# A change to a kernel

A Trainium2 kernel in raw Bass. Each change is traced through the code before it is run; then its result is given, and at the end why.

## The inputs

From the reference program:

~~~python
D_MODEL = 1024
BATCH = 1
SEQ = 256
DEPTH = 2
GRID_W = 64
CTX_LEN = 256
FNET_GROUPS = 4
FNET_CH = 64
D_FNET = FNET_GROUPS * FNET_CH
MLA_HEADS = 6
MLA_Q_RANK = 256
MLA_KV_RANK = 128
MLA_NOPE = 64
MLA_ROPE = 32
MLA_QK = MLA_NOPE + MLA_ROPE
MLA_V = 64
SWA_HEADS = 6
SWA_KV_HEADS = 2
SWA_HEAD_DIM = 64
WINDOW = 128
BLOCK = 128
Q_BLOCK = 128
D_MIX = D_FNET + MLA_HEADS * MLA_V + SWA_HEADS * SWA_HEAD_DIM
IN_SIZES = (D_FNET, MLA_Q_RANK, MLA_KV_RANK, MLA_ROPE,
            SWA_HEADS * SWA_HEAD_DIM, SWA_KV_HEADS * SWA_HEAD_DIM, SWA_KV_HEADS * SWA_HEAD_DIM)
D_IN = sum(IN_SIZES)
IN_SPLITS = tuple(int(v) for v in np.cumsum(IN_SIZES)[:-1])
N_EXPERTS = 16
N_EXPERT_GROUPS = 4
EXPERTS_PER_GROUP = N_EXPERTS // N_EXPERT_GROUPS
TOP_K = 2
D_EXPERT = 512
ROPE_THETA = 10000.0
EPS = 1e-6
kernel_name = "hybrid_dit_fnet_mla_swa_moe"
~~~

The reference program's inputs, by name, type and shape:

~~~text
x: float32 [1, 256, 1024]
c: float32 [1, 1024]
ctx: float32 [1, 256, 1024]
c_ctx: float32 [1024]
ada_w: float32 [2, 1024, 6144]
ada_b: float32 [2, 6144]
norm1_g: float32 [2, 1024]
norm2_g: float32 [2, 1024]
w_in: float32 [2, 1024, 1312]
fnet_w: float32 [2, 4, 64, 64]
mla_cq_g: float32 [2, 256]
mla_ckv_g: float32 [2, 128]
mla_w_uq: float32 [2, 256, 576]
mla_w_uk: float32 [2, 128, 384]
mla_w_uv: float32 [2, 128, 384]
mla_q_g: float32 [2, 96]
mla_k_g: float32 [2, 96]
swa_q_g: float32 [2, 64]
swa_k_g: float32 [2, 64]
swa_sink: float32 [2, 6]
w_out: float32 [2, 1024, 1024]
router_w: float32 [1024, 16]
router_b: float32 [16]
exp_w_gate: float32 [2, 16, 1024, 512]
exp_w_up: float32 [2, 16, 1024, 512]
exp_w_down: float32 [2, 16, 512, 1024]
~~~

## The kernel

This version passes the check below. Parts that the changes do not touch are left out, as marked.

~~~python
from contextlib import ExitStack
import concourse.bass as bass
from concourse import mybir
F32 = mybir.dt.float32
F32R = mybir.dt.float32r
BF16 = mybir.dt.bfloat16
F16 = mybir.dt.float16
I32 = mybir.dt.int32
ALU = mybir.AluOpType
ACT = mybir.ActivationFunctionType
AX = mybir.AxisListType
P = 128
D = 1024
KT = D // P
# ... lines 15 to 19 left out
NH, QKD, HD, KVH = 6, 96, 64, 2
# ... lines 21 to 37 left out
CONST_W = 2001
N_SMALL = 14
B_ID, B_MASK, B_TRI, B_ONE = 0, 128, 640, 768
CONST_B = 896
G_CQ, G_CKV, G_MQ, G_MK, G_SQ, G_SK, G_W = 0, 256, 384, 480, 576, 640, 704
class Stage:
    def __init__(self, sem, items=()):
        self.sem = sem
# ... lines 46 to 71 left out
def build(nc, x, c, ctx, c_ctx, ada_w, ada_b, norm1_g, norm2_g, w_in, fnet_w, mla_cq_g, mla_ckv_g,
          mla_w_uq, mla_w_uk, mla_w_uv, mla_q_g, mla_k_g, swa_q_g, swa_k_g, swa_sink, w_out, router_w,
          router_b, exp_w_gate, exp_w_up, exp_w_down, consts, consts_b, out):
    es = ExitStack()
    def sem(name):
        return es.enter_context(nc.semaphore(name))
# ... lines 78 to 85 left out
    cst = sb("cst", [P, CONST_W])
    cstb = sb("cstb", [P, CONST_B], BF16)
# ... lines 88 to 93 left out
    rwf = sb("rwf", [P, KT, NE])
    rw = sb("rw", [P, KT, 2, NE], F32R)
    rb = sb("rb", [P, NE])
# ... lines 97 to 102 left out
    KIB = 1024
# ... lines 104 to 106 left out
    def at(name, off, shape, dt=F32):
        return nc.alloc_sbuf_tensor_at(name, shape, dt, offset=r_base + off)
    xs = at("xs", 0, [P, NTILES, D])
    gb = at("gb", 16 * KIB, [P, 2, D])
    xn = at("xn", 24 * KIB, [P, 2, D])
    hg = at("hg", 24 * KIB, [P, 2, D])
    s_act = at("s_act", 32 * KIB, [P, 512])
    a_act = at("a_act", 34 * KIB, [P, 512])
    at_hi = at("at_hi", 36 * KIB, [P, 4, P], F32R)
    at_lo = at("at_lo", 38 * KIB, [P, 4, P], F32R)
    yb = at("yb", 40 * KIB, [P, 2, D])
    otmp = at("otmp", 40 * KIB, [P, 2, CHUNK])
    junk = at("junk", 44 * KIB, [P, D])
    gain2 = at("gain2", 32 * KIB, [P, D])
    hgt_hi = at("hgt_hi", 48 * KIB, [P, 2, KT, P], F32R)
    hgt_lo = at("hgt_lo", 56 * KIB, [P, 2, KT, P], F32R)
    ab = at("ab", 48 * KIB, [P, 2, 2, D])
    yy = at("yy", 48 * KIB, [P, 2, 2, D])
    rt_off = 64 * KIB
# ... lines 126 to 137 left out
    pair = at("pair", 34 * KIB, [P, 16, 4, 4])
    pair2 = at("pair2", 35 * KIB, [P, 16, 4, 4])
# ... lines 140 to 147 left out
    gres = rt("gres", [P, 4, NE])
    posm = rt("posm", [P, 4, NE], F16, 2)
    posf = rt("posf", [P, 4, NE])
    iota16 = rt("iota16", [P, P], F16, 2)
    pay = rt("pay", [P, 4, NE, 8], BF16, 2)
    oh = at("oh", 32 * KIB, [P, 2, 4, P], BF16)
    info = rt("info", [P, NE, 8])
    tokf = rt("tokf", [P, NE])
    oobf = rt("oobf", [P, NE])
    gate_s = rt("gate_s", [P, NE])
    idxg = rt("idxg", [P, NE], I32)
    idxs = rt("idxs", [P, NE], I32)
    cur_g = rt("cur_g", [P, 2], I32)
    cur_s = rt("cur_s", [P, 2], I32)
    most = rt("most", [P, 1], I32)
    info_o = rt("info_o", [P, 8])
    calc_o = rt("calc_o", [P, 4])
    idx_o = rt("idx_o", [P, 2], I32)
    tick = rt("tick", [P, 1])
    c_raw = at("c_raw", 64 * KIB, [P, KT, 2])
    c_act = at("c_act", 64 * KIB + 64, [P, KT, 2])
    comb = at("comb", 64 * KIB + 128, [4, P])
# ... lines 170 to 176 stand in the diff
    sq = at("sq", o, [P, 2 * NH * QKD]); o += 2 * NH * QKD * 4
    cn0 = at("cn0", o, [P, 384])
    o += 384 * 4
    ct0 = at("ct0", o, [P, 3, P]); o += 384 * 4
    kdup = at("kdup", o, [P, 2, 2, HD]); o += 256 * 4
    qt_m = at("qt_m", o, [QKD, NH, 256]); o += NH * 256 * 4
    qt_s = at("qt_s", o, [P, 3, 256]); o += 3 * 256 * 4
    kt_m = at("kt_m", o, [QKD, NH, 512]); o += NH * 512 * 4
    kt_s = at("kt_s", o, [P, KVH, 512]); o += KVH * 512 * 4
    qk = [qk0, at("qk1", o, [P, 2 * NH, QKD])]
    cn = [cn0, at("cn1", o + 4608, [P, 384])]
    ct = [ct0, at("ct1", o + 6144, [P, 3, P])]
    pb = at("pb", o, [P, 2, 512]); o += 1024 * 4
    ptb = at("ptb", o, [P, 2, 4, 256]); o += 2048 * 4
    fab = at("fab", o - 4096, [P, 2, 2, 256])
    turn_tmp = at("turn_tmp", o - 4096, [P, 512])
    mx = at("mx", o, [P, 2]); o += 32
    nb = at("nb", o, [P, 2]); o += 32
    sm = at("sm", o, [P, 2]); o += 32
    esk = at("esk", o, [P, 2]); o += 32
    assert o <= REGION, o
    ada_d = nc.dram_tensor("ada_rows", (2, DEPTH * 6 * D), F32).ap()
    h2_d = nc.dram_tensor("h2_rows", (NTILES * P, D), F32).ap()
    y_d = nc.dram_tensor("y_rows", (NTILES * P * 2, D), F32).ap()
    x_d = nc.dram_tensor("x_rows", (SEQ, D), F32).ap()
    identf = cst[:, C_ID:C_ID + P]
    identb = cstb[:, B_ID:B_ID + P]
    dft = cst[:, C_DFT:C_DFT + 1024].rearrange("p (k n) -> p k n", k=2)
    chan = cst[:, C_CHAN:C_CHAN + 256].rearrange("p (s n) -> p s n", s=2)
    rope = cst[:, C_ROPE:C_ROPE + 384].rearrange("p (t n) -> p t n", t=2)
# ... lines 207 to 212 stand in the diff
    setup_dve, setup_act = sem("setup_dve"), sem("setup_act")
    dve_chain, act_chain, pool_chain = sem("dve_chain"), sem("act_chain"), sem("pool_chain")
    ada_copied, ada_comb, ada_row = sem("ada_copied"), sem("ada_comb"), sem("ada_row")
    ada_bias_in = sem("ada_bias_in")
    ada_stored = [sem(f"ada_stored{i}") for i in range(ROWS)]
    ab_in, gb_in = sem("ab_in"), sem("gb_in")
    norms = [(l, w) for l in L for w in (1, 2)]
    def norm_bank(l, w):
        return 4 if (l, w) == (0, 1) else 0
    def norm_tiles(l, w):
        return [2, 3, 0, 1] if w == 1 else out_tiles(l)
    tile_items = [(l, w, t) for l, w in norms for t in norm_tiles(l, w)]
    ab_ready = Stage(sem("ab_ready"), norms)
    sumsq = Stage(sem("sumsq"), tile_items)
    mean_ready = Stage(sem("mean_ready"), tile_items)
    rstd_ready = Stage(sem("rstd_ready"), tile_items)
    h_scaled = Stage(sem("h_scaled"), tile_items)
    h_ready = Stage(sem("h_ready"), tile_items)
    ht_full = Stage(sem("ht_full"), tile_items)
    ht_hi = Stage(sem("ht_hi"), tile_items)
    ht_split = Stage(sem("ht_split"), tile_items)
# ... lines 234 to 264 left out
        Stage(sem(n), units) for n in ("s_full", "nb_ready", "exp_done", "p_norm", "pt_full", "pt_copied"))
# ... lines 266 to 285 left out
        sem(n) for n in ("lg_full", "aff_ready", "msk_ready", "pos_full", "info_full", "idx_ready"))
# ... lines 287 to 290 left out
        sem(n) for n in ("silu_done", "a_ready", "ta_full", "at_hi_done", "at_split"))
    y_ready, tg_full, hgt_hi_done, hgt_split, cur_g_ready, cur_s_ready = (
        sem(n) for n in ("y_ready", "tg_full", "hgt_hi_done", "hgt_split", "cur_g_ready", "cur_s_ready"))
# ... lines 294 to 297 left out
    x_stored = sem("x_stored")
    def layer_sems(name):
        return [sem(f"{name}_{l}") for l in L]
    v_turn, v_oh, v_info, v_idx, v_step, v_gathered, v_scattered = (layer_sems(n) for n in (
        "v_turn", "v_oh", "v_info", "v_idx", "v_step", "v_gathered", "v_scattered"))
    v_rows_full, v_rows_hi, v_rows_lo, v_silu, v_act, v_act_full, v_act_hi, v_act_lo, v_y = (layer_sems(n) for n in (
        "v_rows_full", "v_rows_hi", "v_rows_lo", "v_silu", "v_act", "v_act_full", "v_act_hi", "v_act_lo", "v_y"))
    v_landed = [[sem(f"v_landed{j}_{l}") for j in range(SPL)] for l in L]
    v_hi, v_lo, v_used, v_shift = (layer_sems(n) for n in ("v_hi", "v_lo", "v_used", "v_shift"))
    def more_rounds(l):
        return len(out_tiles(l)) * P // SLOTS - 1
    def overflow(eng, l, one_round, each=None):
        eng.wait_ge(idx_ready, 2 * l + 2)
        biggest = eng.value_load(most[0:1, 0:1], min_val=0, max_val=NTILES * P)
        with eng.If(biggest > SLOTS):
            with eng.Fori(0, more_rounds(l)) as c:
                if each is not None:
                    each(c)
                with eng.Fori(0, NE) as e:
                    n = c * NE + e
                    eng.wait_ge(v_turn[l], n + 1)
                    if each is not None:
# ... lines 320 to 326 stand in the diff
            n[0] += 1
            ins.then_inc(s, 1)
            eng.wait_ge(s, n[0])
        return link
    def load_unit(sp, u, src, i=None, width=512):
        if u >= RAW:
            sp.wait_ge(w_lo, plus(u - RAW + 1, 12, i))
        sp.dma_start(raw[u % RAW][:, :, 0:width], src).then_inc(w_landed[u % RAW], 16)
    def split_hi(act, u, i=None, width=512):
        act.wait_ge(w_landed[u % RAW], plus(16 * (u // RAW + 1), 48, i))
        if u >= SPL:
            act.wait_ge(w_used, plus(u - SPL + 1, 12, i))
        nc.scalar.activation(whi[u % SPL][:, :, 0:width], raw[u % RAW][:, :, 0:width], ACT.Copy).then_inc(w_hi, 1)
    def split_lo(dve, u, i=None, width=512):
        dve.wait_ge(w_hi, plus(u + 1, 12, i))
        nc.vector.tensor_tensor(wlo[u % SPL][:, :, 0:width], raw[u % RAW][:, :, 0:width],
                                whi[u % SPL][:, :, 0:width].bitcast(F32), ALU.subtract).then_inc(w_lo, 1)
    def await_unit(pe, u, i=None):
        pe.wait_ge(w_lo, plus(u + 1, 12, i))
    def product3(out_, hi, lo, whi_, wlo_, first, last):
        nc.tensor.matmul(out_, hi, whi_, start=first, stop=False)
        nc.tensor.matmul(out_, hi, wlo_, start=False, stop=False)
# ... lines 349 to 356 left out
    def out_src(l, ch, kh):
        return w_out[l].rearrange("(kh kk p) n -> kh p kk n", kh=2, p=P)[kh][:, :, ch * 512:(ch + 1) * 512]
    def e_src(w, l, e, part):
        we = w[l][bass.ds(e, 1)]
        if part < 2:
            return we.rearrange("e (kh kk p) n -> kh p (e kk) n", kh=2, p=P)[part]
        return we.rearrange("e (kk p) n -> p (e kk) n", p=P)[:, :, (part - 2) * 512:(part - 1) * 512]
    def after_turn(l, e):
        return u_exp(l) + 6 * e + 4
    def e_base(l, e_s):
        return u_exp(l) + (0 if e_s == 0 else 4 + 6 * (e_s - 1))
    def ada_first(eng, body):
        body(0, None)
        with eng.Fori(0, 2) as i:
            body(ADA_BODY, i)
    def ada_last(eng, body):
        body(3 * ADA_BODY, None)
    def ab_src(s, l, k):
        off = (l * 6 + k) * D
        return ada_d[s, off:off + D].partition_broadcast(P)
    def row_bc(v, l, n):
        return v[l, 0:n].partition_broadcast(P)
# ... lines 379 to 396 stand in the diff
            for ch in range(3):
                for kh in range(2):
                    load_unit(sp, u_in(l) + 2 * ch + kh, in_src(l, ch, kh), width=IN_WIDTH[ch])
            for ch in range(2):
                for kh in range(2):
                    load_unit(sp, u_out(l) + 2 * ch + kh, out_src(l, ch, kh))
            def turn(e, e_s, i, first=False):
                b = e_base(l, e_s)
                for kh in range(2):
                    load_unit(sp, b + kh, e_src(exp_w_gate, l, e, kh), i)
                n = 2
                if not first:
                    for ch in range(2):
                        load_unit(sp, b + 2 + ch, e_src(exp_w_down, l, e - 1, 2 + ch), i)
                    n = 4
                for kh in range(2):
                    load_unit(sp, b + n + kh, e_src(exp_w_up, l, e, kh), i)
            turn(0, 0, None, True)
            with sp.Fori(0, 7) as i:
                turn(i * 2 + 1, 1, i)
                turn(i * 2 + 2, 2, i)
            turn(15, 15, None)
            for ch in range(2):
                load_unit(sp, e_base(l, 16) + ch, e_src(exp_w_down, l, 15, 2 + ch))
            def one_round(e, n):
                for j in range(EXP_UNITS):
                    if j >= SPL:
                        sp.wait_ge(v_lo[l], n * EXP_UNITS + (j - SPL + 1))
                    w = (exp_w_gate, exp_w_up, exp_w_down)[j // 2]
                    sp.dma_start(raw[j % SPL][:], e_src(w, l, e, j % 2 + 2 * (j >= 4))).then_inc(v_landed[l][j % SPL], 16)
            overflow(sp, l, one_round)
    @block.tensor
    def _(pe):
        def ada(g0, i):
            for j in range(ADA_BODY):
                g = g0 + j
                if g >= 2:
                    pe.wait_ge(ada_copied, plus(g - 1, ADA_BODY, i))
                for kh in range(2):
                    u = 2 * g + kh
                    await_unit(pe, u, i)
                    for kk in range(4):
                        k = 4 * kh + kk
                        nc.tensor.matmul(ps[:, g % 2, :], c_st[:, k, :], whi[u % SPL][:, kk, :], start=k == 0, stop=False)
                        mm = nc.tensor.matmul(ps[:, g % 2, :], c_st[:, k, :], wlo[u % SPL][:, kk, :], start=False, stop=k == KT - 1)
                    mm.then_inc(w_used, 1)
# ... lines 443 to 448 stand in the diff
            nc.tensor.matmul(ps[:, 2 + g % 2, :], comb[:], rowp[0:4, g % 2, :],
                             start=True, stop=True).then_inc(ada_comb, 1)
        def norm(l, w):
            tiles = norm_tiles(l, w)
            if w == 2:
                pe.wait_ge(op_scaled.sem, op_scaled.after((l, 1, tiles[-1])))
            elif l:
                pe.wait_ge(y_ready, NE * l)
            for n, t in enumerate(tiles):
                pe.wait_ge(h_ready.sem, h_ready.after((l, w, t)))
                if n >= 2:
                    pe.wait_ge(ht_split.sem, ht_split.after((l, w, tiles[n - 2])))
                for k in range(KT):
                    mm = nc.tensor.transpose(ps[:, norm_bank(l, w) + 2 * (n % 2) + k // 4, k % 4 * P:(k % 4 + 1) * P],
                                             xn[:, n % 2, k * P:(k + 1) * P], identf)
                mm.then_inc(ht_full.sem, 1)
                if w == 2 and n:
                    logits(l, tiles[n - 1])
            if w == 2:
                logits(l, tiles[-1]).then_inc(lg_full, 1)
        def logits(l, t):
            pe.wait_ge(ht_split.sem, ht_split.after((l, 2, t)))
            for k in range(KT):
                for part in (t_hi, t_lo):
                    mm = nc.tensor.matmul(ps[:, 4, t * 2 * NE:(t + 1) * 2 * NE], part[:, k, t * P:(t + 1) * P],
                                          rw[:, k, :, :].rearrange("p a e -> p (a e)"), start=k == 0 and part is t_hi,
# ... lines 475 to 636 left out
        def route(l):
# ... lines 638 to 640 left out
            for t in range(nt + 1):
                last = min(t, nt - 1)
                for t2 in range(last + 1):
                    mm = nc.tensor.matmul(ps[:, 5, t * NE:(t + 1) * NE], cstb[:, (B_TRI if t2 == t else B_ONE):][:, 0:P],
# ... lines 645 to 684 left out
        def experts(l):
# ... lines 686 to 710 left out
            def one_round(e, n):
# ... lines 712 to 717 left out
                pe.wait_ge(v_gathered[l], n * 16 + 16)
                for k in range(KT):
                    mm = nc.tensor.transpose(ps[:, k // 4, k % 4 * P:(k % 4 + 1) * P], hg[:, 0, k * P:(k + 1) * P], identf)
                mm.then_inc(v_rows_full[l], 1)
                pe.wait_ge(v_rows_lo[l], n + 1)
                for j in range(4):
                    pe.wait_ge(v_lo[l], n * EXP_UNITS + (j + 1))
                    for kk in range(4):
                        k = 4 * (j % 2) + kk
                        mm = product3(ps[:, 2 + j // 2, :], hgt_hi[:, 0, k, :], hgt_lo[:, 0, k, :],
                                      whi[j % SPL][:, kk, :], wlo[j % SPL][:, kk, :], k == 0, k == KT - 1)
                    mm.then_inc(v_used[l], 1)
                pe.wait_ge(v_act[l], n + 1)
                for k in range(4):
                    mm = nc.tensor.transpose(ps[:, 4, k * P:(k + 1) * P], a_act[:, k * P:(k + 1) * P], identf)
                mm.then_inc(v_act_full[l], 1)
                pe.wait_ge(v_act_lo[l], n + 1)
                for j in range(4, EXP_UNITS):
                    pe.wait_ge(v_lo[l], n * EXP_UNITS + (j + 1))
                    for k in range(4):
                        mm = product3(ps[:, 1 + j, :], at_hi[:, k, :], at_lo[:, k, :],
# ... lines 739 to 748 stand in the diff
            if l:
                norm(l, 1)
            in_proj(l)
            channel_mix(l)
            for s in [1, 0]:
                for part in (prep_first, prep_last):
                    for t in (2 * s, 2 * s + 1):
                        part(l, t)
                if s in jobs(l):
                    fourier(l, s)
                    attend(l, s)
            out_proj(l)
            norm(l, 2)
            route(l)
            experts(l)
    @block.scalar
    def _(act):
        link = make_chain(act, act_chain)
        def ada(g0, i):
            for j in range(ADA_BODY):
                g = g0 + j
                for kh in range(2):
                    split_hi(act, 2 * g + kh, i)
                if g:
                    copy_rows(g - 1, i)
        def copy_rows(g, i):
            act.wait_ge(w_used, plus(2 * g + 2, 12, i))
# ... lines 776 to 786 stand in the diff
                act.wait_ge(x_in, 32)
            for n, t in enumerate(tiles):
                if w == 2:
                    act.wait_ge(x_upd.sem, x_upd.after((l, 1, t)))
                elif l:
                    act.wait_ge(x_fin.sem, x_fin.after((l - 1, t)))
                if n:
                    act.wait_ge(sumsq.sem, sumsq.after((l, w, tiles[n - 1])))
                nc.scalar.activation(junk[:], xs[:, t, :], ACT.Square, accum_out=ss[:, t:t + 1]).then_inc(sumsq.sem, 1)
            if w == 2:
                act.wait_ge(w_used, u_out(l) + OUT_UNITS)
            for t in tiles:
                act.wait_ge(ht_full.sem, ht_full.after((l, w, t)))
                b = norm_bank(l, w) + 2 * (tiles.index(t) % 2)
                nc.scalar.activation(t_hi[:, :, t * P:(t + 1) * P],
                                     ps[:, b:b + 2, :].rearrange("p b (k t) -> p (b k) t", t=P), ACT.Copy).then_inc(ht_hi.sem, 1)
        def in_proj(l):
            if l:
                act.wait_ge(x_stored, 32)
            for ch in range(3):
                for kh in range(2):
                    split_hi(act, u_in(l) + 2 * ch + kh, width=IN_WIDTH[ch])
# ... lines 809 to 815 left out
        def evacuate(l, ch):
            n = IN_WIDTH[ch]
            for t in in_tiles(l, ch):
                if t >= XT:
                    await_p(act, l, ch, t)
                    nc.scalar.activation(pr[:, t, ch * 512:ch * 512 + n], ps[:, (4 if ch % 2 == 0 else 0) + t, 0:n],
                                         ACT.Copy).then_inc(p_act.sem, 1)
# ... lines 823 to 825 left out
        def copy(out_, in_):
            return nc.scalar.activation(out_, in_, ACT.Copy)
        def square(out_, in_, **kw):
            return nc.scalar.activation(out_, in_, ACT.Square, **kw)
        def prep_squares(l, t):
# ... lines 831 to 834 left out
            else:
                act.wait_ge(setup_dve, 3)
# ... lines 837 to 843 left out
        def prep_heads(l, t):
# ... lines 845 to 852 left out
            if q:
                for n in range(2):
                    b = take((l, t, f"q{n}"))
                    src = ps[:, b, 0:288]
                    square(sq[:, n * 288:(n + 1) * 288], src)
                    copy(qk[par][:, 3 * n:3 * n + 3, :], src.rearrange("p (h d) -> p h d", d=QKD)).then_inc(ring_free.sem, 1)
# ... lines 859 to 863 left out
            src = ps[:, b, 0:384].rearrange("p (h d) -> p h d", d=HD)
            square(sqk[:, :, 0:HD], src).then_inc(qk_squares.sem, 1)
            copy(qk[par][:, NH:2 * NH, 0:HD], src).then_inc(ring_free.sem, 1)
# ... lines 867 to 872 left out
        def prep_turned(l, t):
# ... lines 874 to 876 left out
            for what, dst, at_ in (("tq", qt_m, cols), ("tk", kt_m, keys)):
                if what == "tq" and not q:
                    continue
                for n in range(2):
                    b = take((l, t, f"{what}{n}"))
                    h1 = min(4 * n + 4, NH)
                    copy(dst[:, 4 * n:h1, at_], ps[0:QKD, b, 0:(h1 - 4 * n) * P].rearrange("p (h t) -> p h t", t=P)).then_inc(ring_free.sem, 1)
# ... lines 884 to 888 left out
        def fourier(l, s):
            for ch in range(2):
                b = take((l, s, f"f{ch}"))
                nc.scalar.activation(fab[:, ch, :, :].rearrange("p a t -> p (a t)"), ps[:, b, :], ACT.Copy).then_inc(ring_free.sem, 1)
            b = take((l, s, "fy"))
            src = ps[:, b, :].rearrange("p (c t) -> p c t", c=2)
            nc.scalar.activation(t_hi[:, 0:2, s * 256:(s + 1) * 256], src, ACT.Copy).then_inc(fmix_hi.sem, 1)
            nc.scalar.activation(fab[:, 0, :, :], src, ACT.Copy).then_inc(ring_free.sem, 1)
        def attend(l, s):
# ... lines 898 to 915 left out
            def copy_probs(n):
# ... lines 917 to 921 left out
                nc.scalar.activation(ptb[:, h % 2, 0:nk, q * P:(q + 1) * P],
                                     ps[:, 6 + unit_pos[u] % 2, 0:nk * P].rearrange("p (k t) -> p k t", t=P),
                                     ACT.Copy).then_inc(pt_copied.sem, 1)
            def mixed(h):
# ... lines 926 to 928 left out
                nc.scalar.activation(t_hi[r:r + 64, row // P, s * 256:(s + 1) * 256], ps[r:r + 64, 2 + h % 2, 0:256], ACT.Copy).then_inc(mix_hi.sem, 1)
# ... lines 930 to 945 left out
        def experts(l):
            def rows_hi(e, par, i):
# ... lines 948 to 950 left out
                nc.scalar.activation(hgt_hi[:, par, :, :], ps[:, 0:2, :].rearrange("p b (k t) -> p (b k) t", t=P),
                                     ACT.Copy).then_inc(hgt_hi_done, 1)
            def act_hi(e, i):
                act.wait_ge(ta_full, plus(l * NE + e + 1, 2, i))
                act.wait_ge(w_used, plus(after_turn(l, e) - 2, 12, i))
                nc.scalar.activation(at_hi[:], ps[:, 4, :].rearrange("p (k t) -> p k t", t=P), ACT.Copy).then_inc(at_hi_done, 1)
# ... lines 957 to 961 left out
            def gated(e, par, b, i, ei):
# ... lines 963 to 965 left out
                for ch in range(2):
                    y = nc.scalar.activation(yb[:, par, ch * 512:(ch + 1) * 512], ps[:, 5 + ch, :], ACT.Copy,
# ... lines 968 to 995 left out
            gated(NE - 1, 1, b, None, NE - 1)
            def one_round(e, n):
                def hi(j):
                    act.wait_ge(v_landed[l][j % SPL], n * 32 + (16 + 16 * (j // SPL)))
                    if j >= SPL:
                        act.wait_ge(v_used[l], n * EXP_UNITS + (j - SPL + 1))
                    nc.scalar.activation(whi[j % SPL][:], raw[j % SPL][:], ACT.Copy).then_inc(v_hi[l], 1)
                for j in range(SPL):
                    hi(j)
                act.wait_ge(v_rows_full[l], n + 1)
                nc.scalar.activation(hgt_hi[:, 0, :, :], ps[:, 0:2, :].rearrange("p b (k t) -> p (b k) t", t=P),
                                     ACT.Copy).then_inc(v_rows_hi[l], 1)
                act.wait_ge(v_used[l], n * EXP_UNITS + 2)
                nc.scalar.activation(s_act[:], ps[:, 2, :], ACT.Silu).then_inc(v_silu[l], 1)
                for j in range(SPL, EXP_UNITS):
                    hi(j)
                act.wait_ge(v_act_full[l], n + 1)
                nc.scalar.activation(at_hi[:], ps[:, 4, :].rearrange("p (k t) -> p k t", t=P), ACT.Copy).then_inc(v_act_hi[l], 1)
                act.wait_ge(v_used[l], n * EXP_UNITS + EXP_UNITS)
                for ch in range(2):
                    y = nc.scalar.activation(yb[:, 0, ch * 512:(ch + 1) * 512], ps[:, 5 + ch, :], ACT.Copy, scale=calc_o[:, 2:3])
# ... lines 1017 to 1022 stand in the diff
        for l in L:
            if l:
                norm(l, 1)
            in_proj(l)
            act.wait_ge(ring_full.sem, ring_full.after((l, "m")))
            nc.scalar.activation(mch[:].rearrange("p a b n -> p (a b n)"), ps[:, ring_pos[(l, "m")] % 3, :], ACT.Copy).then_inc(ring_free.sem, 1)
            for s in [1, 0]:
                for part in (prep_squares, prep_root, prep_heads, prep_head_root, prep_turned):
                    for t in (2 * s, 2 * s + 1):
                        part(l, t)
                if s in jobs(l):
                    fourier(l, s)
                    attend(l, s)
            out_proj(l)
            norm(l, 2)
            route(l)
            experts(l)
    @block.vector
    def _(dve):
        link = make_chain(dve, dve_chain)
        v = nc.vector
# ... lines 1044 to 1052 stand in the diff
                g = g0 + j
                for kh in range(2):
                    split_lo(dve, 2 * g + kh, i)
                if g >= 2:
                    take_row(g - 2, i)
        def take_row(g, i):
            dve.wait_ge(ada_comb, plus(g + 1, ADA_BODY, i))
            if g >= ROWS:
                dve.wait_ge(ada_stored[g % ROWS], plus(16 * (g // ROWS), 16 * ADA_BODY // ROWS, i))
            v.tensor_copy(row2[:, g % ROWS, :], ps[0:2, 2 + g % 2, :]).then_inc(ada_row, 1)
        def norm(l, w):
            tiles = norm_tiles(l, w)
            dve.wait_ge(ab_in, 80 * (ab_ready.after((l, w))))
            for s in range(2):
                r = v.scalar_tensor_tensor(out=ab[:, s, 0, :], in0=ab[:, s, 0, :], scalar=1.0, in1=gb[:, 0, :] if w == 1 else gain2[:],
                                           op0=ALU.add, op1=ALU.mult)
            r.then_inc(ab_ready.sem, 1)
            dve.wait_ge(ab_ready.sem, ab_ready.after((l, w)))
            for t in tiles:
                dve.wait_ge(sumsq.sem, sumsq.after((l, w, t)))
                v.tensor_scalar(ms[:, t:t + 1], ss[:, t:t + 1], 1.0 / D, EPS, ALU.mult, ALU.add).then_inc(mean_ready.sem, 1)
            if w == 2:
# ... lines 1075 to 1085 left out
            def rest(n):
# ... lines 1087 to 1090 left out
                v.tensor_tensor(t_lo[:, :, sl], ps[:, b:b + 2, :].rearrange("p b (k t) -> p (b k) t", t=P),
                                t_hi[:, :, sl].bitcast(F32), ALU.subtract).then_inc(ht_split.sem, 1)
# ... lines 1093 to 1128 left out
        def mean(par, c0, c1):
            a = ss2[:, par, c0:c1]
            link(v.tensor_tensor(a, a, cst[:, C_INVN + c0:C_INVN + c1], ALU.mult))
            return v.tensor_tensor(a, a, cst[:, C_INVN + 22 + c0:C_INVN + 22 + c1], ALU.add)
# ... lines 1133 to 1195 left out
        def fourier(l, s):
# ... lines 1197 to 1199 left out
            v.tensor_tensor(t_lo[:, 0:2, sl], fab[:, 0, :, :], t_hi[:, 0:2, sl].bitcast(F32), ALU.subtract).then_inc(fmix_lo.sem, 1)
        def attend(l, s):
# ... lines 1202 to 1224 left out
            def mixed(h):
# ... lines 1226 to 1229 left out
                v.tensor_tensor(t_lo[r:r + 64, row // P, sl], ps[r:r + 64, 2 + h % 2, 0:256],
                                t_hi[r:r + 64, row // P, sl].bitcast(F32), ALU.subtract).then_inc(mix_lo.sem, 1)
# ... lines 1232 to 1253 left out
        def route(l):
# ... lines 1255 to 1268 left out
            def ranks(vals, n, out_):
# ... lines 1270 to 1272 left out
                lt = cst[:, C_LT:C_LT + 16]
# ... lines 1274 to 1280 left out
            link(v.tensor_tensor(se, af, rb[:].unsqueeze(1).to_broadcast([P, nt, NE]), ALU.add))
# ... lines 1282 to 1285 left out
            link(v.tensor_tensor(p1, p1, cst[:, C_DIAG:C_DIAG + 16].unsqueeze(1).to_broadcast([P, ng, 16]), ALU.add))
# ... lines 1287 to 1304 left out
            link(v.tensor_tensor(gr, ga, py[:, :, :, 4], ALU.subtract))
            link(v.tensor_copy(py[:, :, :, 5], gr))
            link(v.tensor_tensor(gr, gr, py[:, :, :, 5], ALU.subtract))
# ... lines 1308 to 1311 left out
            v.tensor_copy(py[:, :, :, 1].rearrange("p t e -> p t e"),
                          cst[:, C_TOK:C_TOK + 1].unsqueeze(2).to_broadcast([P, nt, NE]))
            link(v.tensor_copy(iota16[:], cst[:, C_IOTA:C_IOTA + P]))
# ... lines 1315 to 1339 left out
        def experts(l):
            def rows_lo(e, par, i):
                dve.wait_ge(hgt_hi_done, plus(l * NE + e + 1, 2, i))
                v.tensor_tensor(hgt_lo[:, par, :, :], ps[:, 0:2, :].rearrange("p b (k t) -> p (b k) t", t=P),
                                hgt_hi[:, par, :, :].bitcast(F32), ALU.subtract).then_inc(hgt_split, 1)
            def act_lo(e, i):
                dve.wait_ge(at_hi_done, plus(l * NE + e + 1, 2, i))
                v.tensor_tensor(at_lo[:], ps[:, 4, :].rearrange("p (k t) -> p k t", t=P), at_hi[:].bitcast(F32),
                                ALU.subtract).then_inc(at_split, 1)
# ... lines 1349 to 1385 left out
            def one_round(e, n):
# ... lines 1387 to 1389 left out
                def lo(j):
                    dve.wait_ge(v_hi[l], n * EXP_UNITS + (j + 1))
                    v.tensor_tensor(wlo[j % SPL][:], raw[j % SPL][:], whi[j % SPL][:].bitcast(F32), ALU.subtract).then_inc(v_lo[l], 1)
# ... lines 1393 to 1402 left out
                step(v.scalar_tensor_tensor(out=calc_o[:, 1:2], in0=calc_o[:, 1:2], scalar=2.0, in1=info_o[:, 2:3],
                                            op0=ALU.mult, op1=ALU.add), 4)
                v.tensor_tensor(idx_o[:, 1:2], calc_o[:, 1:2], calc_o[:, 0:1], ALU.add).then_inc(v_idx[l], 1)
                for j in range(SPL):
                    lo(j)
                dve.wait_ge(v_rows_hi[l], n + 1)
                v.tensor_tensor(hgt_lo[:, 0, :, :], ps[:, 0:2, :].rearrange("p b (k t) -> p (b k) t", t=P),
                                hgt_hi[:, 0, :, :].bitcast(F32), ALU.subtract).then_inc(v_rows_lo[l], 1)
                for j in range(SPL, EXP_UNITS):
                    lo(j)
                dve.wait_ge(v_silu[l], n + 1)
                dve.wait_ge(v_used[l], n * EXP_UNITS + 4)
                v.tensor_tensor(a_act[:], s_act[:], ps[:, 3, :], ALU.mult).then_inc(v_act[l], 1)
                dve.wait_ge(v_act_hi[l], n + 1)
                v.tensor_tensor(at_lo[:], ps[:, 4, :].rearrange("p (k t) -> p k t", t=P), at_hi[:].bitcast(F32),
                                ALU.subtract).then_inc(v_act_lo[l], 1)
            overflow(dve, l, one_round, further)
        def finish(l):
            dve.wait_ge(gb_in, 32 * (2 * l + 2))
            for n, t in enumerate(out_tiles(l)):
                f = fin_items.index((l, t))
                dve.wait_ge(y_in[f % 2], 16 * (f // 2 + 1))
# ... lines 1425 to 1430 stand in the diff
        take_row(2 * ADA_CHUNKS - 1, None)
        for l in L:
            if l:
                norm(l, 1)
            in_proj(l)
            dve.wait_ge(small_in, 16 * N_SMALL * (l + 1))
            link(v.tensor_scalar(sinks[:, 1, :], sinks[:, 0, :], -1.0, None, ALU.mult))
            kg = gains[:, G_MK:G_MK + HD]
            link(v.tensor_tensor(kg, kg, gains[:, G_MQ:G_MQ + HD], ALU.mult))
            for s in [1, 0]:
                ta, tb = 2 * s, 2 * s + 1
                for part, t in ((prep_mean, ta), (prep_mean, tb), (prep_latents, ta), (prep_latents, tb),
                                (prep_windowed, ta), (prep_twice, ta), (prep_head_mean, ta), (prep_heads, ta),
                                (prep_windowed, tb), (prep_head_mean, tb), (prep_heads, tb), (prep_twice, tb)):
                    part(l, t)
                if s in jobs(l):
                    fourier(l, s)
                    attend(l, s)
            out_proj(l)
            norm(l, 2)
            route(l)
            experts(l)
            finish(l)
    @block.gpsimd
    def _(pool):
        link = make_chain(pool, pool_chain)
        g_ = nc.gpsimd
        def bound(last, e, i):
            return last if i is None else plus(e, 2, i) | last
        pool.dma_start(xs[:, 0:XT, :], x[0].rearrange("(t p) d -> p t d", p=P)).then_inc(x_in, 16)
        pool.dma_start(xs[:, XT:, :], ctx[0].rearrange("(t p) d -> p t d", p=P)).then_inc(x_in, 16)
        def load_small(l):
            def get(dst, src):
                pool.dma_start(dst, src).then_inc(small_in, 16)
            get(w_uq[:], mla_w_uq[l].rearrange("(k p) n -> p k n", p=P))
            get(w_ukv[:, 0, :], mla_w_uk[l])
            get(w_ukv[:, 1, :], mla_w_uv[l])
            for g0, g1, src in ((G_CQ, G_CKV, mla_cq_g), (G_CKV, G_MQ, mla_ckv_g), (G_MQ, G_MK, mla_q_g),
                                (G_MK, G_SQ, mla_k_g), (G_SQ, G_SK, swa_q_g), (G_SK, G_W, swa_k_g)):
                get(gains[:, g0:g1], row_bc(src, l, g1 - g0))
            get(sinks[:, 0, :], row_bc(swa_sink, l, NH))
# ... lines 1472 to 1479 stand in the diff
            with pool.Fori(0, count) as i:
                for r in range(ROWS):
                    g = r + ROWS * n
                    pool.wait_ge(ada_row, plus(g + 1, ROWS, i))
                    pool.dma_start(ada_d[:, bass.ds(plus(g * CHUNK, ROWS * CHUNK, i), CHUNK)], row2[:, r, :],
                                   accum_op=ALU.add).then_inc(ada_stored[r], 16)
        def load_ab(l, w):
            k = 3 * (w - 1)
            for s in range(2):
                pool.dma_start(ab[:, s, 0, :], ab_src(s, l, k + 1)).then_inc(ab_in, 16)
                pool.dma_start(ab[:, s, 1, :], ab_src(s, l, k)).then_inc(ab_in, 16)
        def load_gain(l, w):
            if w == 1:
                pool.dma_start(gb[:, 0, :], row_bc(norm1_g, l, D)).then_inc(ab_in, 16)
            else:
                pool.dma_start(gain2[:], row_bc(norm2_g, l, D)).then_inc(ab_in, 16)
        def load_gates(l, w):
            for s in range(2):
                pool.dma_start(gb[:, s, :], ab_src(s, l, 3 * w - 1)).then_inc(gb_in, 16)
        def norm(l, w):
            for n, t in enumerate(norm_tiles(l, w)):
# ... lines 1501 to 1515 left out
            pool.wait_ge(cur_g_ready, plus(l * NE + e + 1, 2, i))
            g_.indirect_dma_start(out=hg[:, par, :], out_offset=None, in_=h2_d,
                                  in_offset=bass.IndirectOffsetOnAxis(ap=cur_g[:, par:par + 1], axis=0),
                                  bounds_check=bound(NTILES * P - 1, e, i), oob_is_err=False).then_inc(gathered[par], 16)
        def scatter(l, e, i):
            par = e % 2
            pool.wait_ge(y_ready, plus(l * NE + e + 1, 2, i))
            if l or e >= 2 or i is not None:
                pool.wait_ge(scattered[par], plus(16 * (l * 8 + e // 2), 16, i))
            g_.tensor_copy(cur_s[:, par:par + 1], idxs[:, bass.ds(plus(e, 2, i), 1)]).then_inc(cur_s_ready, 1)
            pool.wait_ge(cur_s_ready, plus(l * NE + e + 1, 2, i))
            g_.indirect_dma_start(out=y_d, out_offset=bass.IndirectOffsetOnAxis(ap=cur_s[:, par:par + 1], axis=0),
                                  in_=yb[:, par, :], in_offset=None,
                                  bounds_check=bound(2 * NTILES * P - 1, e, i), oob_is_err=False).then_inc(scattered[par], 16)
        rounds = ADA_CHUNKS // ROWS
        done = (3 * ADA_BODY - 2) // ROWS
        pool.wait_ge(ada_bias_in, 32)
        ada_rows(0, rounds)
        for r in range(ROWS):
            pool.wait_ge(ada_stored[r], 16 * rounds)
        load_ab(0, 1)
        load_gain(0, 1)
# ... lines 1538 to 1543 stand in the diff
            if l:
                pool.wait_ge(y_sum.sem, y_sum.after((l - 1, 1)))
                load_ab(l, 1)
                load_gain(l, 1)
                norm(l, 1)
            pool.wait_ge(mix_lo.sem, mix_lo.after((l, 0, 2 * NH - 1)))
            if l == 0:
                load_small(1)
                pool.dma_start(xs[:, XT:, :], ctx[0].rearrange("(t p) d -> p t d", p=P)).then_inc(x_in, 16)
                pool.dma_start(xs[:, 0:XT, :], x[0].rearrange("(t p) d -> p t d", p=P)).then_inc(x_in, 16)
            else:
                pool.dma_start(xs[:, 0:XT, :], x_d.rearrange("(t p) d -> p t d", p=P)).then_inc(x_in, 16)
            load_gates(l, 1)
            load_ab(l, 2)
            load_gain(l, 2)
            pool.wait_ge(x_in, (64, 80)[l])
            for ch in range(2):
                for t in out_tiles(l):
                    n = out_items.index((l, ch, t))
                    pool.wait_ge(op_scaled.sem, n + 1)
                    sl = slice(ch * 512, (ch + 1) * 512)
                    g_.tensor_tensor(xs[:, t, sl], xs[:, t, sl], otmp[:, n % 2, :], ALU.add).then_inc(x_upd.sem, 1)
# ... lines 1566 to 1604 left out
            for n, t in enumerate(tiles):
# ... lines 1606 to 1611 left out
                if t < XT:
                    dst = (x_d if l == 0 else out[0])[t * P:(t + 1) * P, :]
                    pool.dma_start(dst, xs[:, t, :]).then_inc(x_stored, 16)
        pool.wait_ge(x_stored, 64)
    es.close()
def shape_constants():
# ... lines 1618 to 1622 left out
    cst = np.zeros((P, CONST_W + P), np.float32)
    cst[:, C_ID:C_ID + P] = np.eye(P)
    ct_, st_ = dft_pair(SEQ)
    both = np.concatenate([ct_, st_], 1).reshape(2, P, 512)
    cst[:, C_DFT:C_DFT + 1024] = both.transpose(1, 0, 2).reshape(P, 1024)
    cc, sc = dft_pair(64)
    norm = 1.0 / np.sqrt(SEQ * 64)
    for n, m in enumerate((cc * norm, -sc * norm)):
        for g in range(2):
            cst[64 * g:64 * g + 64, C_CHAN + n * P + 64 * g:C_CHAN + n * P + 64 * g + 64] = m
# ... lines 1633 to 1643 left out
    cst[:, C_ROPE:C_ROPE + 384] = rope_.transpose(1, 0, 2).reshape(P, 384)
    cst[:, C_IOTA:C_IOTA + P] = np.arange(P)
    j, i = np.meshgrid(np.arange(4), np.arange(4), indexing="ij")
    cst[:, C_LT:C_LT + 16] = (i < j).reshape(-1)
    cst[:, C_DIAG:C_DIAG + 16] = np.where(i == j, -1e30, 0.0).reshape(-1)
    width = np.array([256, 128] + [HD] * 8 + [QKD] * 12, np.float64)
    query = np.array([False] * 2 + [True] * 6 + [False] * 2 + [True] * 6 + [False] * 6)
    cst[:, C_INVN:C_INVN + 22] = np.where(query, 1, 1 / width)
    cst[:, C_INVN + 22:C_INVN + 44] = np.where(query, width, 1) * EPS
    cst[:, C_HALF:C_HALF + 4] = -0.5
    cst[0:4, CONST_W:CONST_W + 2] = [[1, 0], [0, 1], [1, 0], [0, 1]]
    cst[:, C_TOK] = np.arange(P)
    cb = np.zeros((P, CONST_B), np.float32)
# ... lines 1657 to 1663 left out
    return cst, cb
_INS = ["x", "c", "ctx", "c_ctx", "ada_w", "ada_b", "norm1_g", "norm2_g", "w_in", "fnet_w", "mla_cq_g", "mla_ckv_g",
        "mla_w_uq", "mla_w_uk", "mla_w_uv", "mla_q_g", "mla_k_g", "swa_q_g", "swa_k_g", "swa_sink", "w_out",
        "router_w", "router_b", "exp_w_gate", "exp_w_up", "exp_w_down"]
def kernel(**inputs):
# ... lines 1669 to 1672 left out
    cst, cb = shape_constants()
    arrays, args = {}, []
    for name in _INS + ["consts", "consts_b"]:
        a = np.ascontiguousarray({"consts": cst, "consts_b": cb}.get(name, inputs.get(name)))
# ... lines 1677 to 1682 left out
~~~

## The check

Each version is built for the chip and then run in the instruction-level simulator with its race detector on. The run must end, and the outputs must be finite and agree with the reference within bounds. A version can fail by a data race, a semaphore race, a deadlock, NaN or inf, wrong values, a read of memory that it has not written, or a refusal by the build. The simulator fills memory that was never written with NaN and refuses most reads of bytes that still belong to an earlier tile. The race detector takes semaphore waits and drains, with what follows from them, as order. Queue order serves between TensorE's matmuls and transposes, except in the row-tile case below; on another engine it does not order a compute instruction's write after an earlier compute instruction's read, whatever the distance. It also counts as data races, when nothing orders them, two engines on one PSUM bank and 32-partition quadrant, reads included; two matmuls from different row tiles of one tiling mode into one bank and quadrant; and two Pool instructions in which different Q7 cores both read or both write the same 16 partitions, the cores being counted from each operand's start partition. A wait on an engine's compute instruction covers its earlier compute instructions. Most reads of SBUF or PSUM bytes last written under another tensor's name are refused, padding included.

## Change 1, to the kernel above

~~~diff
--- before.py
+++ after.py
@@ -170,7 +170,7 @@
     c_st = at("c_st", 65 * KIB, [P, KT, P], F32R)
     rowp = at("rowp", 32 * KIB, [4, 2, 512])
     row2 = at("row2", 36 * KIB, [2, ROWS, 512])
-    cb_raw = at("cb_raw", 60 * KIB, [P, CONST_B])
+    cb_raw = at("cb_raw", 24 * KIB, [P, CONST_B])
     pr = at("pr", 0, [P, NTILES, D_IN])
     o = NTILES * D_IN * 4
     qk0 = at("qk0", o, [P, 2 * NH, QKD]); o += 2 * NH * QKD * 4
@@ -207,6 +207,7 @@
     half = cst[:, C_HALF:C_HALF + 4]
     maskb = cstb[:, B_MASK:B_MASK + 512].rearrange("p (t n) -> p t n", t=2)
     L = range(DEPTH)
+    c_in = sem("c_in")
     const_in, small_in, x_in = sem("const_in"), sem("small_in"), sem("x_in")
     w_landed = [sem(f"w_landed{i}") for i in range(RAW)]
     w_hi, w_lo, w_used = sem("w_hi"), sem("w_lo"), sem("w_used")
@@ -320,7 +321,7 @@
                         eng.wait_ge(v_shift[l], c + 1)
                     one_round(e, n)
             eng.wait_ge(v_turn[l], more_rounds(l) * NE + 1)
-    N_CONST = 7
+    N_CONST = 5
     def make_chain(eng, s):
         n = [0]
         def link(ins):
@@ -379,18 +380,19 @@
     block = es.enter_context(nc.Block())
     @block.sync
     def _(sp):
-        sp.dma_start(cst[:], consts[:, 0:CONST_W]).then_inc(const_in, 16)
-        sp.dma_start(comb[:], consts[0:4, CONST_W:CONST_W + P]).then_inc(const_in, 16)
-        sp.dma_start(cb_raw[:], consts_b).then_inc(const_in, 16)
         with nc.allow_non_contiguous_dma(reason="two vectors, once"):
-            sp.dma_start(c_raw[:, :, 0:1], c.rearrange("a (k p) -> p k a", p=P)).then_inc(const_in, 16)
-            sp.dma_start(c_raw[:, :, 1:2], c_ctx.rearrange("(k p a) -> p k a", p=P, a=1)).then_inc(const_in, 16)
-        sp.dma_start(rwf[:], router_w.rearrange("(k p) e -> p k e", p=P)).then_inc(const_in, 16)
-        sp.dma_start(rb[:], router_b.partition_broadcast(P)).then_inc(const_in, 16)
+            sp.dma_start(c_raw[:, :, 0:1], c.rearrange("a (k p) -> p k a", p=P)).then_inc(c_in, 16)
+            sp.dma_start(c_raw[:, :, 1:2], c_ctx.rearrange("(k p a) -> p k a", p=P, a=1)).then_inc(c_in, 16)
+        def load_constants():
+            for dst, src in ((cst[:], consts[:, 0:CONST_W]), (comb[:], consts[0:4, CONST_W:CONST_W + P]), (cb_raw[:], consts_b),
+                             (rwf[:], router_w.rearrange("(k p) e -> p k e", p=P)), (rb[:], router_b.partition_broadcast(P))):
+                sp.dma_start(dst, src).then_inc(const_in, 16)
         def ada_loads(g, i):
             for j in range(ADA_BODY):
                 for kh in range(2):
                     load_unit(sp, 2 * (g + j) + kh, ada_src(g + j, i, kh), i)
+                if g + j == 0:
+                    load_constants()
         ada_first(sp, ada_loads)
         ada_last(sp, ada_loads)
         for l in L:
@@ -443,6 +445,8 @@
                 if g:
                     combine(g - 1, i)
         def combine(g, i):
+            if g == 0:
+                pe.wait_ge(const_in, 16 * N_CONST)
             pe.wait_ge(ada_copied, plus(g + 1, ADA_BODY, i))
             if g >= 2:
                 pe.wait_ge(ada_row, plus(g - 1, ADA_BODY, i))
@@ -739,10 +743,10 @@
                                       whi[j % SPL][:, k, :], wlo[j % SPL][:, k, :], k == 0, k == 3)
                     mm.then_inc(v_used[l], 1)
             overflow(pe, l, one_round)
-        pe.wait_ge(const_in, 16 * N_CONST)
-        pe.wait_ge(setup_dve, 5)
+        pe.wait_ge(setup_dve, 3)
         ada_first(pe, ada)
         norm(0, 1)
+        pe.wait_ge(setup_dve, 5)
         ada_last(pe, ada)
         combine(2 * ADA_CHUNKS - 1, None)
         for l in L:
@@ -776,11 +780,10 @@
             if g >= 2:
                 act.wait_ge(ada_comb, plus(g - 1, ADA_BODY, i))
             nc.scalar.activation(rowp[0:4, g % 2, :], ps[0:4, g % 2, :], ACT.Copy).then_inc(ada_copied, 1)
-        act.wait_ge(const_in, 16 * N_CONST)
+        act.wait_ge(c_in, 32)
         link(nc.scalar.activation(c_act[:], c_raw[:], ACT.Silu))
         act.wait_ge(setup_dve, 1)
         nc.scalar.activation(c_st[:, :, 0:2], c_act[:], ACT.Copy).then_inc(setup_act, 1)
-        nc.scalar.activation(rw[:, :, 0, :], rwf[:], ACT.Copy).then_inc(setup_act, 1)
         def norm(l, w):
             tiles = norm_tiles(l, w)
             if (l, w) == (0, 1):
@@ -1017,6 +1020,8 @@
                 y.then_inc(v_y[l], 1)
             overflow(act, l, one_round)
         ada_first(act, ada)
+        act.wait_ge(const_in, 16 * N_CONST)
+        nc.scalar.activation(rw[:, :, 0, :], rwf[:], ACT.Copy).then_inc(setup_act, 1)
         norm(0, 1)
         ada_last(act, ada)
         copy_rows(2 * ADA_CHUNKS - 1, None)
@@ -1044,9 +1049,7 @@
         nc.vector.memset(c_st[:].rearrange("p k n -> p (k n)").bitcast(F32), 0.0).then_inc(setup_dve, 1)
         v.memset(ss2[:], 1.0)
         v.memset(wbd[:], 0.0).then_inc(setup_dve, 1)
-        dve.wait_ge(setup_act, 2)
-        v.tensor_tensor(rw[:, :, 1, :], rwf[:], rw[:, :, 0, :].bitcast(F32), ALU.subtract).then_inc(setup_dve, 1)
-        v.tensor_copy(cstb[:], cb_raw[:]).then_inc(setup_dve, 1)
+        dve.wait_ge(setup_act, 1)
         v.tensor_tensor(c_st[:, :, 2:4], c_act[:], c_st[:, :, 0:2].bitcast(F32), ALU.subtract).then_inc(setup_dve, 1)
         def ada(g0, i):
             for j in range(ADA_BODY):
@@ -1425,6 +1428,9 @@
                 link(v.tensor_tensor(yy[:, f % 2, 0, :], yy[:, f % 2, 0, :], yy[:, f % 2, 1, :], ALU.add))
                 v.tensor_tensor(yy[:, f % 2, 0, :], yy[:, f % 2, 0, :], gb[:, stream(t), :], ALU.mult).then_inc(y_sum.sem, 1)
         ada_first(dve, ada)
+        dve.wait_ge(setup_act, 2)
+        v.tensor_tensor(rw[:, :, 1, :], rwf[:], rw[:, :, 0, :].bitcast(F32), ALU.subtract).then_inc(setup_dve, 1)
+        v.tensor_copy(cstb[:], cb_raw[:]).then_inc(setup_dve, 1)
         norm(0, 1)
         ada_last(dve, ada)
         take_row(2 * ADA_CHUNKS - 2, None)
@@ -1472,8 +1478,6 @@
             for n in range(4):
                 r = 64 * (n % 2)
                 get(wbd[r:r + 64, n // 2, r:r + 64], fnet_w[l, n])
-        pool.wait_ge(setup_dve, 2)
-        load_small(0)
         for n in range(2):
             pool.dma_start(ada_d[n:n + 1, :], ada_b.rearrange("(a l) n -> a (l n)", a=1)).then_inc(ada_bias_in, 16)
         def ada_rows(n, count):
@@ -1538,6 +1542,8 @@
         ada_rows(rounds, done - rounds)
         norm(0, 1)
         ada_rows(done, 2 * rounds - done)
+        pool.wait_ge(setup_dve, 2)
+        load_small(0)
         for l in L:
             for r in range(ROWS):
                 pool.wait_ge(ada_stored[r], 32 * rounds)
~~~

### Trace

1. The hunks in order.
- `cb_raw` moves from 60 KiB to 24 KiB, shape `[P, 896]` fp32.
- New semaphore `c_in`.
- `N_CONST` goes from 7 to 5.
- SP issues the two `c_raw` loads first on `c_in`; `load_constants` (cst, comb, cb_raw, rwf, rb) comes after the units of chunk 0, on `const_in`.
- PE: `combine` at g == 0 waits `const_in`; the start waits `setup_dve` 3, and 5 is awaited after `norm(0, 1)`.
- ACT: the start waits `c_in` 32; the `rw` high part moves behind `ada_first` with a `const_in` wait.
- DVE: the start waits `setup_act` 1 and writes `c_st[:, :, 2:4]` as the third increment; `rw` low and `cstb` move behind `ada_first` as 4 and 5.
- Pool: `load_small(0)` with its wait moves behind the last `ada_rows`.

2. Counts of the load semaphores. `c_in` gets two DMAs of 16, so 32 is the full sum. `const_in` gets five entries in the tuple, 80, and both waits ask 16 * 5 = 80. Both waits ask the full total, so no partial sum of several DMAs can meet them. The Trainium skill's DMA page says only the full increment means that all data landed, and that is what is awaited. `load_constants` runs where `g + j == 0`. SP calls `body(0, None)`, where only j = 0 qualifies, and the later bodies start at ADA_BODY or 3 * ADA_BODY. It is issued exactly once.

3. Does chunk 0 start without the constants? ACT waits `c_in` 32, writes `c_act` through `link`, waits `setup_dve` 1 (the `c_st` memset) and writes `c_st[:, :, 0:2]`, making `setup_act` 1. DVE has issued the memsets (1, 2) and waits `setup_act` 1, so both `c_act` and `c_st[:, :, 0:2]` are complete. It writes `c_st[:, :, 2:4]`, making 3. PE waits 3, which by way of DVE's own wait covers ACT's part and the memset. Chunk 0's matmuls read only `c_st`, `whi` and `wlo`. Nothing there reads a constant.

4. `combine` reads `comb`. Its first call is `combine(0, None)` at j = 1 of the first body; `if g == 0` holds and 80 is awaited. In the loop body g0 = ADA_BODY, so `combine(g - 1, i)` starts at ADA_BODY - 1, never 0, but follows the earlier wait on the same queue. PE's `norm(0, 1)` then reads `identf` in `cst`, again behind that wait.

5. Could the late loads form a cycle? SP issues units 0 and 1, then the constants, which wait for nothing beyond whatever those units wait. Should RAW be as small as 1, unit 1 would wait `w_lo` 1, which needs `w_hi` 1 from ACT, whose start needs only `c_in` and `setup_dve` 1. PE's wait for 80 in `combine(0)` needs SP only. No cycle.

6. End of `ada_first`. `ADA_BODY // ` and 12 units per trip give ADA_BODY = 6, so chunks 0 to 17 are covered. ACT's last `copy_rows(16)` waits `ada_comb` 15, given by `combine(14)`, which needs `ada_row` 13 from `take_row(12)`. DVE's last in that phase is `take_row(15)`, waiting `ada_comb` 16, from `combine(15)`, which needs `ada_copied` 16 and `ada_row` 14. All lie before the moved blocks. ACT then waits 80, writes `rw[:, :, 0, :]` and raises `setup_act` to 2. DVE waits 2 after its own `ada_first`; ACT's phase needs no DVE work beyond it. PE's `combine(16)` needs `ada_row` 15, also inside it. Then PE's `norm(0, 1)` precedes its wait for `setup_dve` 5; DVE raises 4 and 5 before its own norm, so PE waits for nothing behind itself.

7. The moved `setup_dve` numbers. ACT has a wait of 3 in `prep_squares` at l == 0. The old third increment was `rw` low, the new one is the `c_st` tail. What would ACT need there? `ss2` was memset on DVE before increment 2, so 3 still covers it. `rw` low is read by PE in `logits`, behind PE's wait for 5. Pool's wait for 2 still covers the `wbd` memset before `load_small(0)` writes it.

8. DVE's readers of constants. `rwf` and `cb_raw` are read after `setup_act` 2, and ACT issued that increment after its `const_in` wait, so the landed DMAs are ordered by the chain. The same chain covers `cst` and `rb` in DVE's route. Any Pool or ACT reader of `half` inside `norm(0, 1)` works on means; `mean_ready` comes from DVE after this point, and ACT has its own wait. The Pool norm lines are left out, though its input has to be these statistics.

9. The bytes of `cb_raw`. 896 * 4 = 3584, so 24576 to 28160. `gb` ends at 24576 exactly; `xn` and `hg` start there; `row2` and `rowp` start at 32 KiB or later; `xs` ends at 16384. Before the copy into `cstb`, who writes 24 to 27.5 KiB? `xn` is first written in `norm(0, 1)`. Could that write overtake the copy's read of `cb_raw`? Rows cannot be scaled without the statistics: DVE's `mean_ready` increments are issued after the `cstb` copy, and a wait on them covers it. If DVE itself writes `xn`, its `dve.wait_ge(ab_ready.sem, ...)` awaits a later DVE instruction than the copy. Both ways the read is finished first. `pr` covers 0 upwards only in `in_proj`, later still.

10. The old place at 60 KiB lies under `ab` (48 to 64 KiB). Pool's `load_ab(0, 1)` may now run before the copy, as it waits only for the first rounds of `ada_stored`. With `cb_raw` gone from there no clash remains. `c_raw`, `c_act`, `comb` and `c_st` lie from 64 KiB: 64 + 64 bytes, then 512 up to 64 KiB + 640, and `c_st` at 65 KiB. `comb` landing late overlaps none of them.

11. `load_small(0)` late. The printed DVE wait is `small_in` 16 * 14 after `in_proj(0)`. The Pool reaches the loads after `ada_rows(done, ...)`, which needs the rows DVE produces before its layer loop. PE and ACT readers such as the channel mix come later; their waiting lines are left out, but a count of 224 serves wherever the loads are issued. `load_small(1)` waits for `mix_lo` of layer 0, and DVE passed 224 before that, so the two sets cannot mix. No consumer printed stands between the old and new positions.

12. Operand rules. The moved instructions are unchanged in form, in SBUF, on ACT and DVE. `cstb` and `rw` are read on PE only behind 5; DVE's own later reads follow its self-wait on `ab_ready`.

13. Weighing. No fault follows from the printed lines. The riskiest new access is `cb_raw` under `xn`; the `mean_ready` increments and the `ab_ready.sem` self-wait, both behind the `cstb` copy, close it. What remains open is omitted lines with hard-coded counts or early readers of small weights. The forecast is that the version should pass.

Verdict before the run: it passes the check (chance of passing: 88 in 100).

### Result

The version passed the check.

## Why change 1 passed

A near version read memory that it had not written, or went out of bounds:

~~~text
RuntimeError: Attempt to read data for sbuf tensor cb_raw_102 (id: 89) accessed memory that's potentially conflicting with
  - ab_63 (line 108, 
~~~

From that version to this one:

~~~diff
--- before.py
+++ after.py
@@ -171,5 +171,5 @@
     rowp = at("rowp", 32 * KIB, [4, 2, 512])
     row2 = at("row2", 36 * KIB, [2, ROWS, 512])
-    cb_raw = at("cb_raw", 60 * KIB, [P, CONST_B])
+    cb_raw = at("cb_raw", 24 * KIB, [P, CONST_B])
     pr = at("pr", 0, [P, NTILES, D_IN])
     o = NTILES * D_IN * 4
~~~

The easiest place to break is the storage under `cb_raw`. The copy `v.tensor_copy(cstb[:], cb_raw[:])` has moved behind `ada_first(dve, ada)`, which covers chunks 0 to 17. Pool's `load_ab(0, 1)` waits only for `ada_stored[r]` at `16 * rounds`, the first 12 chunks, and nothing printed makes it wait for the copy.

`ab` is `[P, 2, 2, D]` in fp32, 16 KiB from 48 to 64 KiB. The old `cb_raw` at 60 KiB, 3584 bytes, lay in its last quarter, `ab[:, 1, 1, :]`. The near version kept that offset, and its message reports a read of `cb_raw` conflicting with `ab`. The rule is the checker's: most reads of bytes last written under another tensor's name are refused, and this copy's read is one of them.

At `24 * KIB` the buffer spans 24576 to 28160 and no longer meets `ab`. It lies under `xn`, first needed in `norm(0, 1)`. DVE issues the `cstb` copy ahead of its norm, so the `mean_ready` increments follow the copy, and a wait on them covers it. The lines that write `xn` are left out, so that link is likely rather than shown.

In the kernel before the change, the 60 KiB place was protected because the copy stood before `ada_first` on DVE. The rows that Pool stores before `load_ab` depend on later DVE instructions.

The trace in hindsight. The forecast was right. Step 10 decided it: it saw that `load_ab(0, 1)` "may now run before the copy" and that moving `cb_raw` away from 60 KiB removes the clash, which is what the near version's message shows. Step 9 closed the new place under `xn`. It rested on left-out lines for who writes `xn`, as did step 8 for Pool's norm, step 7 for what ACT needs at its wait for 3, and step 11 for the early readers of the small weights. The pass settles these doubts for the simulator only; no chip run is given.

To carry over. When a read of a staging buffer is moved later, list every tensor whose offset range overlaps the buffer and check that each one's first write is still ordered after the moved read.
